# A change to a kernel

A Trainium2 kernel in raw Bass for eight cores. Each change is traced through the code before it is run; then its result is given, and at the end why.

## The inputs

From the reference program:

~~~python
D_MODEL = 1024
BATCH = 1
SEQ = 1024
DEPTH = 1
DEC_BATCH = 8
DEC_SEQ = 16
PAST_LEN = 512
CHUNK = 64
PLE_DIM = 256
EPS = 1e-6
N_BRANCH = 3
SC_WIDTH = D_MODEL
SC_KERNEL = 3
SSM_INNER = 2 * D_MODEL
SSM_HEAD_DIM = 64
SSM_HEADS = SSM_INNER // SSM_HEAD_DIM
SSM_GROUPS = 4
SSM_STATE = 128
SSM_CONV = 4
SSM_CONV_DIM = SSM_INNER + 2 * SSM_GROUPS * SSM_STATE
CF_WIDTH = D_MODEL
CF_KERNEL = 31
FF_DIM = 2816
FF_KERNEL = 3
OFF_SC = N_BRANCH * D_MODEL
OFF_Z = OFF_SC + 3 * SC_WIDTH
OFF_XBC = OFF_Z + SSM_INNER
OFF_DT = OFF_XBC + SSM_CONV_DIM
OFF_CF = OFF_DT + SSM_HEADS
N_IN = OFF_CF + 2 * CF_WIDTH
kernel_name = "hybrid_streaming_encoder_step"
~~~

The reference program's inputs, by name, type and shape, before any split over the cores:

~~~text
x_prompt: float32 [1, 1024, 1024]
x_sample: float32 [8, 16, 1024]
p_prompt: float32 [1, 1, 1024, 256]
p_sample: float32 [1, 8, 16, 256]
state_short_conv: float32 [1, 8, 2, 1024]
state_ssm_conv: float32 [1, 8, 3, 3072]
state_ssm: float32 [1, 8, 32, 64, 128]
state_cf_conv: float32 [1, 8, 30, 1024]
state_ffn_conv: float32 [1, 8, 2, 5632]
g_mix: float32 [1, 1024]
w_in: float32 [1, 1024, 13344]
sc_conv_w: float32 [1, 3, 1024]
w_sc_out: float32 [1, 1024, 1024]
ssm_conv_w: float32 [1, 4, 3072]
ssm_conv_b: float32 [1, 3072]
ssm_dt_bias: float32 [1, 32]
ssm_a_log: float32 [1, 32]
ssm_d: float32 [1, 32]
ssm_norm_g: float32 [1, 2048]
w_ssm_out: float32 [1, 2048, 1024]
cf_conv_w: float32 [1, 31, 1024]
cf_conv_b: float32 [1, 1024]
cf_ln_g: float32 [1, 1024]
cf_ln_b: float32 [1, 1024]
w_cf_out: float32 [1, 1024, 1024]
w_o: float32 [1, 1024, 1024]
g_ffn: float32 [1, 1024]
w_up: float32 [1, 1024, 5632]
ff_conv_w: float32 [1, 3, 5632]
ff_conv_b: float32 [1, 5632]
w_down: float32 [1, 2816, 1024]
g_ple: float32 [1, 1024]
w_ple_gate: float32 [1, 1024, 1024]
w_ple_proj: float32 [1, 256, 1024]
g_final: float32 [1024]
~~~

## The kernel

This version passes the check below. Parts that the changes do not touch are left out, as marked.

~~~python
from contextlib import ExitStack
import numpy as np
import concourse.bass as bass
from concourse import mybir
F32 = mybir.dt.float32
F32R = mybir.dt.float32r
ALU = mybir.AluOpType
ACT = mybir.ActivationFunctionType
NCORES = 8
P = 128
D = 1024
TP = 1024
TS = 16
KD = D // P
HEADS, HD, GROUPS, NST = 32, 64, 4, 128
HG = HEADS // GROUPS
INNER = HEADS * HD
XJ = INNER // P
XBC = INNER + 2 * GROUPS * NST
FF = 2816
FK = FF // P
PLE = 256
EPS = 1e-6
OFF_SC = 3 * D
OFF_Z = OFF_SC + 3 * D
OFF_XBC = OFF_Z + INNER
OFF_DT = OFF_XBC + XBC
OFF_CF = OFF_DT + HEADS
MAIN = TP // NCORES
FAR, NEAR = 28, 4
T = FAR + TS + NEAR + MAIN
M = TS + NEAR + MAIN
SM = TS + NEAR
NM = NEAR + MAIN
PRE = TP - MAIN
NPT = PRE // P
CK, SK, XK, FFK = 31, 3, 4, 3
CFW = CK - 1 + TS + FAR + NEAR + MAIN
CFO = CFW - (CK - 1)
SCW = SK - 1 + M
FFW = FFK - 1 + M
W = TS + PRE + NM
WC = W // 3
WB = -(-W // P)
XH = XK - 1
CW = XH + M
CBW = XH + TS + XH + NM
DT_BLOCKS = [M + PRE] + list(range(SM, M + PRE, P))
LATE = 2
WARM = 12
TAB = {}
# ... lines 52 to 58 left out
NTAB = _col
SB, SR = 32, 3 * 32
CST = {"ident": 0, "tri": P, "aft": 2 * P, "tri0": 3 * P, "aft0": 3 * P + SB, "msk": 3 * P + SB + SR,
       "mskx": 3 * P + SB + SR + 2}
NCST = CST["mskx"] + 2 * P
OST = {"cf": 0, "sc": KD * 2 * (CK - 1), "xbc": KD * 2 * (CK - 1) + KD * 4, "ff": KD * 2 * (CK - 1) + KD * 4 + 24 * 6}
NOST = OST["ff"] + 2 * FK * 4
# ... lines 66 to 91 left out
UNITS = make_units()
NU = len(UNITS)
UNIT = {(k, m): n for n, (k, m, _) in enumerate(UNITS)}
TILES = [(n, i, nk, sum(t[:i])) for n, (_, _, t) in enumerate(UNITS) for i, nk in enumerate(t)]
NT = len(TILES)
LAST_TILE = {n: q for q, (n, _, _, _) in enumerate(TILES)}
FIRST_TILE = {n: LAST_TILE[n] - len(UNITS[n][2]) + 1 for n in range(NU)}
U_PRE, U_POST, U_DT = UNIT["B", 0], UNIT["z", 0], UNIT["dt", 0]
NR, NH = 8, 2
def count_by(engine_of, n):
    seen, out = {}, []
    for q in range(n):
        e = engine_of(q)
        seen[e] = seen.get(e, 0) + 1
        out.append(seen[e])
    return out
def late(n):
    return UNITS[n][0] in ("cfg", "cfa") and UNITS[n][1] < LATE
def evac_engine(n):
    kind = UNITS[n][0]
    if kind in ("B", "dt", "x"):
        return "prefix"
    if kind == "cfg":
        return "dve" if late(n) else "act"
    return "act" if kind in ("C", "sc_c", "z", "ga", "gc", "gb", "pp") else "dve"
EVAC_COUNT = count_by(evac_engine, NU)
def p_lo_engine(k):
    return "pool" if k in (1, 4) else "dve"
P_LO_COUNT = count_by(p_lo_engine, KD)
CF_PARTS = 4
def conv_unit(ci):
    return UNIT["C", ci] if ci < 4 else UNIT["B", ci - 4] if ci < 8 else UNIT["x", ci - 8]
def make_schedule():
    after = [[] for _ in range(NU)]
    mid = [[] for _ in range(NU)]
    def place(n, lag, step):
        after[min(n + lag, NU - 1)].append(step)
# ... lines 129 to 146 left out
                place(n, 0, ("sc_u", m))
        if kind == "C":
            place(n, 0, ("cE", m))
            place(n, 0, ("cT", m))
            place(n, 1, ("cS", m))
    for k in range(KD):
        place(5 + 4 * (k // 2), k % 2, ("p_sq", k))
    place(20, 0, ("p_mean",))
    place(22, 0, ("p_rstd",))
    for k in range(KD):
        place(25 + 3 * k // 2, 0, ("p_lo", k))
    for k in range(KD):
        place(22 + 3 * k // 2, 0, ("p_n", k))
    place(U_PRE - 5, 0, ("split", U_PRE))
    place(U_PRE - 4, 0, ("split", U_PRE + 1))
    for n in range(U_PRE, U_POST):
        kind, m, _ = UNITS[n]
        i = n - U_PRE
        if kind == "dt":
            place(n, 0, ("dt_raw",))
            place(n, 0, ("XT", 0))
            place(n, 0, ("split", n + 2))
            continue
        ci = {"B": 4 + m, "x": 8 + m}[kind]
        if kind == "x" and m >= 1 or kind == "B" and m >= 2 or (kind, m) == ("x", 0):
            place(n, 0, ("XT", ci - 5))
        place(n, 0, ("cE", ci))
# ... lines 174 to 187 left out
    for n in range(U_POST, NU):
# ... lines 189 to 200 left out
        if kind == "pg":
            place(n, 0, ("gate", m))
            place(n, 1, ("h_sq", kind, m))
    for step, o in ((("XH", XJ - 2), 2), (("ln_sum", 0), 2), (("ln_mean",), 3), (("XT", XJ + GROUPS - 1), 4), (("XH", XJ - 1), 5),
                    (("ln_sum", 1), 5), (("ln_var",), 6), (("S_b",), 7), (("S_x0",), 9), (("S_e0h", 0), 11), (("S_e0h", 1), 13),
                    (("S_e0",), 15), (("S_m0a",), 17), (("S_xr",), 20), (("S_m0h", 0), 19), (("S_m0h", 1), 21), *((("S_m0c", p), (12, 14, 16, 18, 20, 22, 23, 24)[p]) for p in range(8)),
                    (("S_m0b",), 24),
                    (("S_hhg",), 27), (("S_hh",), 27), (("S_hsg",), 30), (("S_hs",), 30),
                    (("S_r1", 0), 31), (("S_e1h", 0), 32), (("S_e1h", 1), 33), (("S_e1",), 33), (("S_x1",), 35), (("S_da", 0), 37),
                    (("S_r1", 1), 37), (("S_da", 1), 39), (("S_r1", 2), 39), (("S_db", 0), 40), (("S_da", 2), 42), (("S_r1", 3), 42),
                    (("S_g2", 0), 42), (("S_db", 1), 43), (("S_gs", 0), 43), (("S_da", 3), 45), (("S_g2", 1), 45), (("S_db", 2), 46),
                    (("S_gs", 1), 46), (("S_gn", 0), 47), (("S_db", 3), 48), (("S_go", 0), 48), (("S_gn", 1), 48), (("S_g2", 2), 48),
                    (("S_gs", 2), 49), (("S_go", 1), 50), (("S_g2", 3), 50), (("S_gn", 2), 51), (("S_gs", 3), 51), (("S_go", 2), 52),
                    (("S_gn", 3), 53), (("S_go", 3), 54), (("S_hm",), 55)):
        place(U_POST, o, step)
    for m in range(KD):
        place(UNIT["z", 4], m + 1, ("ln_out", m))
    place(UNIT["wo", KD - 1], 1, ("norm_h", 0))
    place(UNIT["dn", KD - 1], 1, ("norm_h", 1))
    s = []
    for n in range(NU):
        if U_PRE <= n < U_POST:
            s.append(("U", n, 0))
            s += mid[n]
# ... lines 225 to 231 left out
SCHEDULE = make_schedule()
STAT = {"norm_w": 0, "norm_p": 1, "ln_mean": 2, "ln_var": 3, "norm_h0": 4, "norm_h1": 5, "final": 6}
XT_LAST = XJ + GROUPS
class Own:
    def __init__(self, eng, sem):
        self.eng, self.sem, self.n = eng, sem, 0
    def mark(self, ins):
        ins.then_inc(self.sem, 1)
        self.n += 1
    def wait(self, but=0):
        self.eng.wait_ge(self.sem, self.n - but)
    def do(self, ins):
        self.mark(ins)
        self.wait()
def build(nc, A, O):
    with ExitStack() as ctx:
        sems = {}
        def S(name):
            if name not in sems:
                sems[name] = ctx.enter_context(nc.semaphore(name))
            return sems[name]
        top = [(nc.sbuf_base + 63) // 64 * 64]
        def at(name, cols, offset, dt=F32):
            assert offset + cols * 4 <= nc.sbuf_usable_end, (name, offset + cols * 4, nc.sbuf_usable_end)
            return nc.alloc_sbuf_tensor_at(name, [P, cols], dt, offset=offset)
        where = {}
        def take(name, cols, dt=F32):
            where[name] = top[0]
            top[0] += -(-cols * 4 // 32) * 32
            return at(name, cols, where[name], dt)
        w_at = top[0]
        w_raw = [take(f"w_raw{s}", D) for s in range(NR)]
        w_lo = [at(f"w_lo{s}", D, w_at + s * D * 4, F32R) for s in range(NR)]
# ... lines 265 to 278 left out
        h_win = take("h_win", INNER)
        ya_op = take("ya_op", KD * M)
        region = top[0]
        xp = take("xp", KD * W)
        p_lo = at("p_lo", KD * W, where["xp"], F32R)
# ... lines 284 to 297 left out
        dt_r, da_sum = (at(n, nd, where["h_win"] + i * nd * 4) for i, n in enumerate(("dt_r", "da_sum")))
        dec = at("dec", NPT * HEADS, where["x_dec"])
        assert top[0] <= nc.sbuf_usable_end
        top[0] = region
# ... lines 302 to 304 left out
        zs, ys = take("zs", XJ * M), take("ys", XJ * M)
        sq_v = at("sq_v", KD * CFO, where["ys"])
        h_str = take("h_str", INNER)
        behind = top[0]
        xdt1, e_main = take("xdt1", INNER), take("e_main", INNER)
        r1 = take("r1", HG * P)
        r1h, r1l = at("r1h", HG * P, where["r1"], F32R), take("r1l", HG * P, F32R)
        lm = [take(f"lm{b}", HG * P) for b in range(2)]
        r0, lm0 = at("r0", HEADS * SM, where["xdt1"], F32R), at("lm00", HEADS * SM, where["xdt1"] + 4096)
        xdt0, xdd0 = at("xdt0", INNER, where["e_main"]), at("xdd0", INNER, where["r1"])
        xr0 = take("xr0", INNER, F32R)
        x_rep, b_rep = at("x_rep", XJ * SR, where["yc_op"]), at("b_rep", GROUPS * SR, where["yc_op"] + XJ * SR * 4)
        assert XJ * SR + GROUPS * SR <= 2 * KD * M and where["wo_op"] == where["yc_op"] + KD * M * 4
        aft_r, aft0_r, da_h, da_l = take("aft_r", P, F32R), take("aft0_r", SB, F32R), take("da_h", HEADS), take("da_l", HEADS)
        da0_r = take("da0_r", HEADS)
        assert where["lm0"] == where["r1l"] + HG * P * 4 and where["r1l"] == where["r1"] + HG * P * 4
        yb_op = take("yb_op", XJ * M)
        bt1, bt0s, bt0h = take("bt1", GROUPS * P), take("bt0s", GROUPS * P, F32R), take("bt0h", GROUPS * P, F32R)
# ... lines 323 to 333 left out
        sq_h, pp_s = take("sq_h", KD * M), take("pp_s", KD * M)
# ... lines 335 to 339 left out
        PS = ctx.enter_context(nc.psum_tensor("PS", [P, 8, 512], F32))
        def flat(b0, nb, rows=P):
            return PS[0:rows, b0:b0 + nb, :].rearrange("p b n -> p (b n)")
        def tcol(name, i):
            return tab[:, TAB[name] + i:TAB[name] + i + 1]
        def chunk(t, k, w, lo=0, hi=None):
            return t[:, k * w + lo:k * w + (w if hi is None else hi)]
        def h_m(k):
            return chunk(h_res, k, T, FAR)
        def by_head(ap, n):
            return ap.rearrange("p (h n) -> p h n", h=n)
        def thirds(ap):
            return ap.rearrange("p (c n) -> p c n", c=3)
        def halves(ap):
            return ap.rearrange("p (b n) -> p b n", b=2)
        def width(n):
            return T if UNITS[n][0] in ("cfg", "cfa") else CW if UNITS[n][0] == "C" else M
        def bank(n):
            return n % 4 if n < U_PRE else (n - U_POST + 3) % 4
        def slot(n):
            return PS[:, bank(n), 0:width(n)]
        def slot_p(n, rows=P):
            b = 3 * ((n - U_PRE) % 2)
            return PS[0:rows, b:b + 3, 0:WC]
        def c_(name, w, rows=P):
            return cst[0:rows, CST[name]:CST[name] + w]
        ident = c_("ident", P)
        def wait_unit(eng, n):
            eng.wait_ge(S("tile_mm"), LAST_TILE[n] + 1)
        def wait_evac(eng, n):
            eng.wait_ge(S("evac_" + evac_engine(n)), EVAC_COUNT[n])
        def wait_evac_p(eng, n):
            if n == U_DT:
                eng.wait_ge(S("dt_raw"), 1)
            else:
                kind, m, _ = UNITS[n]
                eng.wait_ge(S("conv_tap"), m + (5 if kind == "B" else 9))
        def wait_glu(eng, m):
            if m < LATE:
                eng.wait_ge(S("glu"), m + 1)
            else:
                wait_evac(eng, UNIT["cfa", m])
        def win_dst(ci):
            return (c_win, ci) if ci < 4 else (b_win, ci - 4) if ci < 8 else (x_win, ci - 8)
        def conv_ch(ci):
            return 20 + ci if ci < 4 else 16 + ci - 4 if ci < 8 else ci - 8
        def conv_width(ci):
            return CBW if ci < 4 else XH + W
        def operand(n, k):
            kind = UNITS[n][0]
            if kind in ("cfg", "cfa"):
                return chunk(gx if late(n) else nf, k, T)
            if kind == "C":
                return chunk(nf, k, T, FAR - XH)
            if kind in ("ya", "yc", "yb", "wo", "dn", "pp"):
                return chunk({"ya": ya_op, "yc": yc_op, "yb": yb_op, "wo": wo_op, "dn": u_op, "pp": p_in}[kind], k, M)
            if kind in ("ua", "ub", "pg"):
                return chunk(gh, k, M)
            return chunk(nf, k, T, FAR)
        READY = {("cfg", 0): ("gx", 0), ("cfg", LATE): ("nf", 0), ("ya", 0): ("ya_op", 0), ("yc", 0): ("yc_op", 0), ("yb", 0): ("yb_op", 0),
                 ("wo", 0): ("wo_op", 0), ("ua", 0): ("gh", 0), ("dn", 0): ("u_op", 0), ("pg", 0): ("gh", KD)}
        def sg_user(kind, m):
            order = ("cfg", "sc_c", "ga", "gc")
            user = {"cfg": "cfa", "sc_c": "sc_h", "ga": "ya", "gc": "yc"}
            if m >= 2:
                return user[kind], m - 2
            i = order.index(kind)
            return (user[order[i - 1]], KD - 2 + m) if i else None
        ST_PS, ST_OUT = "stat_ps", "stat_out"
        block = ctx.enter_context(nc.Block())
        @block.sync
        def _(sp):
            half, wh = KD * T // 2, KD * P // 2
            for b in range(2):
                sp.dma_start(h_res[:, b * half:(b + 1) * half], A["xw"][:, b * half:(b + 1) * half]).then_inc(S(f"x_in{b}"), 16)
                sp.dma_start(w_raw[0][:, b * wh:(b + 1) * wh], A["w"][0, :, b * wh:(b + 1) * wh]).then_inc(S("w_in0" if b else "w_first"), 16)
            for q, (n, i, nk, k0) in enumerate(TILES):
                if q == 0:
                    continue
                if q >= NR:
                    sp.wait_ge(S("tile_mm"), q - NR + 1)
                sp.dma_start(w_raw[q % NR][:, 0:nk * P], A["w"][q, :, 0:nk * P]).then_inc(S(f"w_in{q % NR}"), 16)
                if q in (3, 7, 11, 15):
                    b = q // 4
                    sp.dma_start(xp[:, 2 * b * W:(2 * b + 2) * W], A["xp"][:, 2 * b * W:(2 * b + 2) * W]).then_inc(S(f"xp_in{b}"), 16)
                if q == 10:
                    sp.dma_start(cst[:, :], A["cst"]).then_inc(S("cst_in"), 16)
                    sp.dma_start(dt_mask[:, :], A["dt_mask"]).then_inc(S("mask_in"), 16)
                if q == FIRST_TILE[UNIT["ua", 2]]:
                    sp.wait_ge(S("hs_new"), 1)
                    sp.dma_start(O["ssm"][:, 0:INNER], h_str[:, :]).then_inc(S("out_hs"), 16)
                if q == FIRST_TILE[UNIT["ua", 6]]:
                    sp.wait_ge(S("h_end"), 1)
                    sp.dma_start(O["ssm"][:, INNER:2 * INNER], h_win[:, :]).then_inc(S("out_he"), 16)
            sp.wait_ge(S("st_ff"), 2 * FK)
            sp.wait_ge(S("st_sc"), 1)
            sp.wait_ge(S("st_cf"), 1)
            sp.wait_ge(S("st_xbc"), 24)
            sp.dma_start(O["st"][:, :], states[:, :]).then_inc(S("out_st"), 16)
            for b in range(2):
                sp.wait_ge(S("y_done"), b + 1)
                sp.dma_start(O["y"][:, 4 * b * M:(4 * b + 4) * M], y_out[:, 4 * b * M:(4 * b + 4) * M]).then_inc(S(f"out_y{b}"), 16)
            for name in ("out_hs", "out_he", "out_st", "out_y0", "out_y1"):
                sp.wait_ge(S(name), 16)
        @block.tensor
        def _(pe):
            def prefix_product(n, part):
                kind, m, _ = UNITS[n]
                i, q = n - U_PRE, FIRST_TILE[n]
                if part == 0:
                    if n == U_PRE:
                        wait_evac(pe, UNIT["C", 2])
                    elif n == U_PRE + 1:
                        wait_evac(pe, UNIT["C", 3])
                        pe.wait_ge(S("xpn"), KD)
                    else:
                        wait_evac_p(pe, n - 2)
                    pe.wait_ge(S("w_lo"), i + 1)
                for k in range(4 * part, 4 * part + 4):
                    if n == U_PRE:
                        pe.wait_ge(S("p_lo_" + p_lo_engine(k)), P_LO_COUNT[k])
                    wh, wl = w_hi[i % NH][:, k * P:(k + 1) * P], w_lo[q % NR][:, k * P:(k + 1) * P]
                    for z, (w, t) in enumerate(((wh, p_hi), (wh, p_lo), (wl, p_hi))):
                        for c in range(3):
                            last = pe.matmul(slot_p(n)[:, c, :], w, chunk(t, k, W, c * WC, (c + 1) * WC),
                                             start=k == 0 and z == 0, stop=k == KD - 1 and z == 2)
                if part == 1:
                    last.then_inc(S("tile_mm"), 1)
            def product(n):
                kind, m, sizes = UNITS[n]
                if n == U_POST:
                    wait_evac_p(pe, U_POST - 2)
                elif U_POST < n < U_POST + 4:
                    wait_evac_p(pe, U_POST - 1)
                elif n >= 4:
                    wait_evac(pe, n - 4)
                if kind == "pp" and m == 0:
                    pe.wait_ge(S("p_in"), 16)
                nk_all = sum(sizes)
                for q in range(FIRST_TILE[n], LAST_TILE[n] + 1):
                    _, _, nk, k0 = TILES[q]
                    if q == 0:
                        pe.wait_ge(S("w_first"), 16)
                    else:
                        pe.wait_ge(S(f"w_in{q % NR}"), 16 * (q // NR + 1))
                    for kk in range(nk):
                        k = k0 + kk
                        if q == 0 and kk == nk // 2:
                            pe.wait_ge(S("w_in0"), 16)
                        if (kind, m) in READY:
                            name, base = READY[kind, m]
                            pe.wait_ge(S(name), base + k + 1)
                        last = pe.matmul(slot(n), w_raw[q % NR][:, kk * P:(kk + 1) * P], operand(n, k), start=k == 0, stop=k == nk_all - 1)
                    last.then_inc(S("tile_mm"), 1)
            def mean(out, rows):
                for k, r in enumerate(rows):
                    last = pe.matmul(out, ones[:, :], r, start=(k == 0), stop=(k == len(rows) - 1))
                last.then_inc(S(ST_PS), 1)
            def per_head(rows, w, blk, col, part):
                for h in range(part * HEADS // 2, (part + 1) * HEADS // 2):
                    o = col(h // 2)
                    last = pe.matmul(o[64 * (h % 2):64 * (h % 2) + 64, :],
                                     da_tok[0:rows, blk * HEADS + h:blk * HEADS + h + 1].to_broadcast([rows, HD]), w,
                                     start=True, stop=True)
                return last
            def state_add(bt, rows, xd):
                for g in range(GROUPS):
                    last = pe.matmul(PS[:, 4 + g, :], bt[0:rows, g * P:(g + 1) * P], xd[0:rows, g * 512:(g + 1) * 512],
                                     start=True, stop=True)
                return last
# ... lines 510 to 512 left out
            for step in SCHEDULE:
# ... lines 514 to 552 left out
                elif kind == "XT":
                    n, = arg
                    pe.wait_ge(S("silu"), GROUPS + n + 1)
                    if n == 0:
                        pe.wait_ge(S("xpn"), KD)
                    elif n <= GROUPS:
                        pe.wait_ge(S("bt_evac"), n)
# ... lines 560 to 574 left out
                    for i in range(NPT):
                        last = pe.matmul(PS[:, 7, 3 * P:4 * P], b_tok[:, (i * GROUPS + g) * P:(i * GROUPS + g + 1) * P],
                                         x_dec[:, i * P:(i + 1) * P], start=(i == 0), stop=(i == NPT - 1))
                    last.then_inc(S("xh_ps"), 1)
                elif kind == "ln_mean":
                    pe.wait_ge(S("ln_sum"), 1)
                    wait_evac_p(pe, U_POST - 2)
                    mean(PS[:, 5, 0:CFO], [chunk(sq_v, k, CFO) for k in range(2)])
                elif kind == "ln_var":
                    pe.wait_ge(S("ln_sum"), 2)
                    mean(PS[:, 5, 0:CFO], [chunk(sq_v, k, CFO) for k in range(2)])
                elif kind == "S_b":
                    pe.wait_ge(S("silu"), 24)
# ... lines 588 to 620 left out
                elif kind == "S_hhg":
                    pe.wait_ge(S("m0_y"), 1)
                    pe.wait_ge(S("xr_lo"), 1)
                    state_add(bt0h, SR, xr0).then_inc(S("hh_ps"), 1)
                elif kind == "S_m0a":
                    pe.wait_ge(S("r0"), 1)
# ... lines 627 to 647 left out
                elif kind == "S_hsg":
                    pe.wait_ge(S("h_win"), 1)
                    state_add(bt0s, SR, xr0).then_inc(S("hs_ps"), 1)
                elif kind == "S_e1h":
                    part, = arg
                    pe.wait_ge(S("hs_new"), 1)
                    last = per_head(P, c_("tri", P), 1, lambda j: PS[:, 4 + j // 4, (j % 4) * P:(j % 4 + 1) * P], part)
                    if part:
                        last.then_inc(S("e1_ps"), 1)
                elif kind == "S_da":
                    g, = arg
                    pe.wait_ge(S("r1"), g + 1)
                    if g:
                        pe.wait_ge(S("da_exp"), g)
                    else:
                        pe.wait_ge(S("xdt1"), 1)
                    for r in (r1h, r1l):
                        for z in range(2):
                            last = pe.matmul(PS[:, 4 + z, :], aft_r[:, :], r[:, z * 512:(z + 1) * 512], start=r is r1h, stop=r is r1l)
                    last.then_inc(S("da_ps"), 1)
                elif kind == "S_db":
                    g, = arg
                    pe.wait_ge(S("lm"), g + 1)
                    pe.wait_ge(S("xdt1"), 1)
                    if g:
                        pe.wait_ge(S("db_y"), g)
                    for r in range(HG):
                        h = g * HG + r
                        pe.matmul(PS[64 * (r % 2):64 * (r % 2) + 64, 6, r // 2 * P:(r // 2 + 1) * P], xdt1[:, h * HD:(h + 1) * HD],
                                  lm[g % 2][:, r * P:(r + 1) * P], start=True, stop=True)
# ... lines 678 to 696 left out
                elif kind == "h_sq":
                    i, k = ("wo", "dn", "pg").index(arg[0]), arg[1]
                    if k == KD - 1:
                        if i == 0:
                            pe.wait_ge(S("h_end"), 1)
                        pe.wait_ge(S("h_sum"), (KD - 2) * (i + 1))
                        pe.matmul(PS[:, 5 + i, 0:M], ones[:, :], sq_h[:, 0:M], start=True, stop=False)
                        pe.wait_ge(S("h_sq"), KD * (i + 1))
                        pe.matmul(PS[:, 5 + i, 0:M], ones[:, :], chunk(sq_h, k, M), start=False, stop=True).then_inc(S(ST_PS), 1)
        @block.scalar
        def _(act):
            own = Own(act, S("act_own"))
            A_ = nc.scalar.activation
            def load(dst, src, name):
                act.dma_start(dst, src).then_inc(S(name), 16)
            def root_table():
                A_(unused[:, :], eps[:, :], ACT.Sqrt)
            def root(out, src, idx, scale=1.0):
                act.wait_ge(S(ST_PS), idx + 1)
                A_(out, src, ACT.Sqrt, bias=eps[:, 0:1], scale=scale).then_inc(S(ST_OUT), 1)
            load(tab[:, 0:KD], A["tab"][:, 0:KD], "g_in")
            half = KD * T // 2
            act.wait_ge(S("consts"), 1)
            root_table()
            for b in range(2):
                act.wait_ge(S(f"x_in{b}"), 16)
# ... lines 723 to 725 left out
            for step in SCHEDULE:
                kind, arg = step[0], step[1:]
                if kind == "norm_w":
                    root(rstd[:, :], PS[:, 6, 0:T], 0)
                elif kind == "p_sq":
                    k, = arg
                    act.wait_ge(S(f"xp_in{k // 2}"), 16)
                    if k >= 2:
                        act.wait_ge(S("sq_sum"), k - 1)
                    A_(sq_p[k % 2][:, :], chunk(xp, k, W), ACT.Square).then_inc(S("sq_p"), 1)
                elif kind == "p_mean":
                    act.wait_ge(S(ST_PS), 2)
                    last = WB - 1
                    rows = W - last * P
                    A_(rstd_t[:, 0:last], PS[:, 6, 0:last], ACT.Sqrt, bias=eps[:, 0:1])
                    A_(rstd_t[0:rows, last:WB], PS[0:rows, 6, last:WB], ACT.Sqrt, bias=eps[0:rows, 0:1]).then_inc(S(ST_OUT), 1)
                elif kind == "p_n":
                    k, = arg
                    act.wait_ge(S("xpn"), k + 1)
                    A_(chunk(p_hi, k, W), chunk(xp, k, W), ACT.Copy).then_inc(S("p_hi"), 1)
                elif kind == "split":
                    n, = arg
# ... lines 748 to 758 left out
                elif kind == "E" and evac_engine(arg[0]) == "act":
# ... lines 760 to 762 left out
                    if what in ("cfg", "sc_c", "ga", "gc"):
# ... lines 764 to 766 left out
                        elif user:
                            wait_evac(act, UNIT[user])
                    wait_unit(act, n)
                    dst = {"z": lambda: chunk(zs, m, M), "gb": lambda: chunk(gb, m, M), "pp": lambda: chunk(pp_s, m, M)}.get(
                        what, lambda: sg[m % 2][:, 0:w])()
                    A_(dst, slot(n), {"z": ACT.Silu, "sc_c": ACT.Copy, "pp": ACT.Copy}.get(what, ACT.Sigmoid)).then_inc(S("evac_act"), 1)
                    if (what, m) == ("pp", KD // 2 - 1):
                        root_table()
                elif kind == "E" and UNITS[arg[0]][0] == "pg":
                    n, = arg
                    m = UNITS[n][1]
                    wait_evac(act, n)
                    A_(pgt[m % 4][:, :], pgt[m % 4][:, :], ACT.Sigmoid).then_inc(S("fn_pg"), 1)
                elif kind == "E" and UNITS[arg[0]][0] in ("wo", "dn"):
                    n, = arg
                    what, m, _ = UNITS[n]
                    i = ("wo", "dn").index(what)
                    wait_evac(act, n)
                    if i:
                        act.wait_ge(S(ST_PS), STAT["norm_h0"] + i)
                    A_(chunk(sq_h, m, M), h_m(m), ACT.Square).then_inc(S("h_sq"), 1)
                    if what == "dn" and m == KD - 2:
                        root_table()
                elif kind == "E" and UNITS[arg[0]][:2] == ("yb", 0):
                    act.wait_ge(S("yb_op"), XJ)
                    load(p_in[:, :], A["p"], "p_in")
# ... lines 793 to 867 left out
                elif kind == "XH":
                    j, = arg
                    act.wait_ge(S("xh_ps"), j + 1)
                    A_(chunk(h_win, j, P), PS[:, 7, 3 * P:4 * P], ACT.Copy).then_inc(S("h_ev"), 1)
                    if j == XJ - 1:
                        act.wait_ge(S("x_dec"), XJ)
# ... lines 874 to 904 left out
                elif kind == "S_xr":
                    act.wait_ge(S("xdd0"), 1)
                    A_(xr0[0:SR, :], xdd0[0:SR, :], ACT.Copy).then_inc(S("xr_hi"), 1)
                elif kind == "S_e1":
                    act.wait_ge(S("e1_ps"), 1)
                    A_(e_main[:, :], flat(4, 4), ACT.Exp).then_inc(S("e1_act"), 1)
                elif kind == "S_da":
                    g, = arg
                    act.wait_ge(S("da_ps"), g + 1)
                    if g >= 2:
                        act.wait_ge(S("db_ps"), g - 1)
# ... lines 916 to 922 left out
                elif kind == "S_gn":
                    g, = arg
                    act.wait_ge(S("gn_ps"), g + 1)
                    if g >= 2:
                        act.wait_ge(S("yb_op"), 4 * (g - 2) + 4)
                    A_(rg[g % 2][:, :], PS[:, 4 + g % 2, 0:M], ACT.Sqrt, bias=eps[:, 0:1],
                       scale=float(D) / (INNER // GROUPS)).then_inc(S("gn_out"), 1)
                elif kind == "gate":
                    m, = arg
                    act.wait_ge(S("h_new"), m + 1)
                    if m == 0:
                        act.wait_ge(S(ST_PS), STAT["norm_h1"] + 1)
                    A_(chunk(sq_h, m, M), h_m(m), ACT.Square).then_inc(S("h_sq"), 1)
                    if m == KD - 1:
                        root_table()
                elif kind == "norm_h":
                    i, = arg
                    root(rstd[:, 0:M], PS[:, 5 + i, 0:M], STAT[f"norm_h{i}"])
                elif kind == "ff_tap":
                    half, m = arg
                    ch, s = half * FK + m, 2 * half + m % 2
                    wait_evac(act, UNIT["ub" if half else "ua", m])
                    if m >= 2:
                        act.wait_ge(S("u_op"), m - 1)
# ... lines 947 to 955 left out
        def _(pool):
            TT = nc.gpsimd.tensor_tensor
            def pre_state(ci):
                ch = conv_ch(ci)
                if ci < 2:
                    pool.wait_ge(S("sq_sum"), KD)
                else:
                    pool.wait_ge(S("conv_taps"), ci - 1)
                pool.tensor_copy(pre[ci % 2][:, 0:XH], tab[:, TAB["st_xbc"] + ch * XH:TAB["st_xbc"] + (ch + 1) * XH]).then_inc(S("pre_st"), 1)
            def ff_state(half, m):
                ch, rows = half * FK + m, FFK - 1
                pool.tensor_copy(fb[2 * half + m % 2][:, 0:rows], tab[:, TAB["st_ff"] + ch * rows:TAB["st_ff"] + (ch + 1) * rows])\
                    .then_inc(S("ff_state"), 1)
# ... lines 969 to 972 left out
            for step in SCHEDULE:
# ... lines 974 to 1013 left out
                elif kind == "E" and UNITS[arg[0]][:2] == ("sc_b", KD - 1):
                    rows = SK - 1
                    wait_evac(pool, UNIT["sc_h", KD - 1])
                    pool.wait_ge(S("sc_state"), 1)
                    dst = states[:, OST["sc"]:OST["sc"] + KD * 2 * rows].rearrange("p (k b r) -> p k b r", k=KD, b=2)
# ... lines 1019 to 1030 left out
                elif kind == "S_e0":
                    pool.wait_ge(S("dt_tok"), 1)
                    pool.wait_ge(S("cst_in"), 16)
                    pool.wait_ge(S("da_l"), 1)
                    TT(by_head(r0[0:2 * SB, :], HEADS), da0_r[0:2 * SB, :].unsqueeze(2).to_broadcast([2 * SB, HEADS, SM]),
                       c_("tri0", SM, 2 * SB).unsqueeze(1).to_broadcast([2 * SB, HEADS, SM]), ALU.mult).then_inc(S("r0"), 1)
# ... lines 1037 to 1040 left out
                elif kind == "S_m0b":
                    pool.wait_ge(S("m0b_ps"), 1)
                    TT(by_head(h_win[:, :], HEADS), by_head(h_win[:, :], HEADS),
                       ea[:, HEADS:2 * HEADS].unsqueeze(2).to_broadcast([P, HEADS, HD]), ALU.mult).then_inc(S("hh_pool"), 1)
                elif kind == "S_hh":
                    TT(by_head(h_str[:, :], HEADS), by_head(h_str[:, :], HEADS),
                       ea[:, 0:HEADS].unsqueeze(2).to_broadcast([P, HEADS, HD]), ALU.mult).then_inc(S("hs_pool"), 1)
                elif kind == "S_r1":
                    g, = arg
                    if g:
                        pool.wait_ge(S("da_ps"), g)
                    else:
                        pool.wait_ge(S("xr_lo"), 1)
                    for r, d in ((r1h, da_h), (r1l, da_l)):
                        ins = TT(by_head(r[:, :], HG), d[:, g * HG:(g + 1) * HG].unsqueeze(2).to_broadcast([P, HG, P]),
                                 c_("tri", P).unsqueeze(1).to_broadcast([P, HG, P]), ALU.mult)
                    ins.then_inc(S("r1"), 1)
                elif kind == "S_db":
                    g, = arg
                    pool.wait_ge(S("db_ps"), g + 1)
                    cols, heads = slice(g * HG * HD, (g + 1) * HG * HD), slice(g * HG, (g + 1) * HG)
                    for t, decay in ((xdt1, dec1[:, heads]), (h_win, ea[:, 2 * HEADS + g * HG:2 * HEADS + (g + 1) * HG])):
                        ins = TT(by_head(t[:, cols], HG), by_head(t[:, cols], HG), decay.unsqueeze(2).to_broadcast([P, HG, HD]), ALU.mult)
                    ins.then_inc(S("hm_pool"), 1)
                elif kind == "norm_h" and arg[0] == 0:
                    wait_unit(pool, UNIT["yb", KD - 1])
                    for half in range(2):
                        for m in range(2):
                            ff_state(half, m)
                elif kind == "ff_taps":
                    half, m = arg
                    ch, s, rows = half * FK + m, 2 * half + m % 2, FFK - 1
                    wait_evac(pool, UNIT["ub" if half else "ua", m])
                    c0 = OST["ff"] + ch * 2 * rows
                    pool.tensor_copy(states[:, c0:c0 + rows], fb[s][:, FFW - rows:FFW])
# ... lines 1076 to 1080 left out
        def _(ve):
            own = Own(ve, S("dve_own"))
            TT, STT, TSC = nc.vector.tensor_tensor, nc.vector.scalar_tensor_tensor, nc.vector.tensor_scalar
            def invert(row, idx):
                ve.wait_ge(S(ST_OUT), idx + 1)
                own.do(nc.vector.reciprocal(row, row))
            def tap(out, src, w):
                return STT(out=out, in0=src, scalar=w, in1=out, op0=ALU.mult, op1=ALU.add)
# ... lines 1089 to 1095 left out
            for step in SCHEDULE:
# ... lines 1097 to 1116 left out
                elif kind == "p_n":
                    k, = arg
                    ve.wait_ge(S("rstd_row"), 1)
                    STT(out=chunk(xp, k, W), in0=chunk(xp, k, W), scalar=tcol("g_mix", k), in1=flat(5, 3)[:, 0:W],
                        op0=ALU.mult, op1=ALU.mult).then_inc(S("xpn"), 1)
                elif kind == "p_lo" and p_lo_engine(arg[0]) == "dve":
                    k, = arg
                    ve.wait_ge(S("xpn"), k + 1)
                    ve.wait_ge(S("p_hi"), k + 1)
                    TT(chunk(p_lo, k, W), chunk(xp, k, W), chunk(p_hi, k, W).bitcast(F32), ALU.subtract)\
# ... lines 1127 to 1133 left out
                elif kind == "E" and evac_engine(arg[0]) == "dve":
# ... lines 1135 to 1142 left out
                    elif what == "sc_h":
                        wait_evac(ve, UNIT["sc_c", m])
                        ve.wait_ge(S("sc_state"), 1)
                        wait_unit(ve, n)
# ... lines 1147 to 1152 left out
                    elif what == "ya":
                        wait_evac(ve, UNIT["ga", m])
                        wait_unit(ve, n)
                        TT(chunk(acc, m, M), ps, sg[m % 2][:, 0:M], ALU.mult).then_inc(S("evac_dve"), 1)
                    elif what == "yc":
                        wait_evac(ve, UNIT["gc", m])
                        wait_unit(ve, n)
                        t = tmp[m % 2][:, :]
# ... lines 1161 to 1163 left out
                    elif what == "yb":
                        wait_evac(ve, UNIT["gb", m])
                        wait_unit(ve, n)
                        t = tmp[m % 2][:, :]
# ... lines 1168 to 1171 left out
                    elif what in ("wo", "dn"):
                        wait_unit(ve, n)
                        TT(h_m(m), h_m(m), ps, ALU.add).then_inc(S("evac_dve"), 1)
                        wait_evac(ve, n)
                        TSC(chunk(gh, m, M), h_m(m), tcol("g_ffn" if what == "wo" else "g_ple", m), None, ALU.mult).then_inc(S("gh"), 1)
                    elif what in ("ua", "ub"):
                        half = int(what == "ub")
# ... lines 1179 to 1261 left out
                elif kind == "sc_u":
                    m, = arg
                    wait_evac(ve, UNIT["sc_h", m])
                    own.do(TSC(u_buf[:, :], chunk(scb, m, SCW, 0, M), tcol("sc_w", m * SK), None, ALU.mult))
                    for t in range(1, SK):
# ... lines 1267 to 1278 left out
                elif kind == "h_sq":
                    i, k = ("wo", "dn", "pg").index(arg[0]), arg[1]
                    if 1 <= k < KD - 1:
                        ve.wait_ge(S("h_sq"), KD * i + k + 1)
                        if k > 1:
                            ve.wait_ge(S("h_sum"), (KD - 2) * i + k - 1)
                        TT(sq_h[:, 0:M], sq_h[:, 0:M], chunk(sq_h, k, M), ALU.add).then_inc(S("h_sum"), 1)
                elif kind == "S_gs":
                    g, = arg
# ... lines 1288 to 1298 left out
                elif kind == "S_b":
# ... lines 1300 to 1313 left out
                    own.do(nc.vector.tensor_copy(da0_r[0:2 * SB, :].bitcast(F32R), da_tok[0:2 * SB, 0:HEADS]))
                    TT(da0_r[SB:2 * SB, :], da_tok[SB:2 * SB, 0:HEADS], da0_r[SB:2 * SB, :], ALU.subtract).then_inc(S("da_l"), 1)
                elif kind == "S_xr":
                    mid_ = slice(SB, 2 * SB)
                    ve.wait_ge(S("xr_hi"), 1)
                    TT(xr0[mid_, :], xdd0[mid_, :], xr0[mid_, :].bitcast(F32), ALU.subtract).then_inc(S("xr_lo"), 1)
                elif kind in ("S_x0", "S_x1"):
                    rows, blk, dst, name = (SR, 0, xdt0, "x0") if kind == "S_x0" else (P, 1, xdt1, "x1")
# ... lines 1322 to 1345 left out
                elif kind == "S_da":
                    g, = arg
                    ve.wait_ge(S("da_exp"), g + 1)
                    x = by_head(lm[g % 2][:, :], HG)
                    TT(x, x, cbm1[:, g * P:(g + 1) * P].unsqueeze(1).to_broadcast([P, HG, P]), ALU.mult).then_inc(S("lm"), 1)
                elif kind == "S_db":
                    g, = arg
# ... lines 1353 to 1361 left out
                elif kind == "S_g2":
                    g, = arg
                    ve.wait_ge(S("db_y"), g + 1)
                    ve.wait_ge(S("m0_y"), 1)
                    wait_evac(ve, UNIT["z", 4 * g + 3])
                    y = ys[:, 4 * g * M:(4 * g + 4) * M]
                    TT(y, y, zs[:, 4 * g * M:(4 * g + 4) * M], ALU.mult).then_inc(S("ysz"), 1)
# ... lines 1369 to 1393 left out
                elif kind == "gate":
                    m, = arg
                    g = pgt[m % 4][:, :]
                    ve.wait_ge(S("fn_pg"), m + 1)
                    wait_evac(ve, UNIT["pp", m])
                    own.do(TT(g, g, chunk(pp_s, m, M), ALU.mult))
                    TT(h_m(m), h_m(m), g, ALU.add).then_inc(S("h_new"), 1)
                    ve.wait_ge(S("h_new"), m + 1)
                    own.mark(TSC(chunk(hgf, m, M), h_m(m), tcol("g_final", m), None, ALU.mult))
                elif kind == "final":
                    own.wait()
                    invert(rstd[:, 0:M], STAT["final"])
                    for b in range(2):
                        TT(by_head(y_out[:, 4 * b * M:(4 * b + 4) * M], 4), by_head(hgf[:, 4 * b * M:(4 * b + 4) * M], 4),
                           rstd[:, 0:M].unsqueeze(1).to_broadcast([P, 4, M]), ALU.mult).then_inc(S("y_done"), 1)
def by_channel(x):
    r, c = x.shape
    return np.ascontiguousarray(x.reshape(r, c // P, P).transpose(2, 1, 0).reshape(P, c // P * r))
# ... lines 1412 to 1426 left out
    def put(name, x):
        t[:x.shape[0], TAB[name]:TAB[name] + x.shape[1]] = x
# ... lines 1429 to 1458 left out
OUTPUTS = {"y": (P, KD * M), "ssm": (P, 2 * INNER), "st": (P, NOST)}
def kernel(**inputs):
    import concourse.bacc as bacc
    from concourse.bass_utils import run_bass_kernel_spmd
    X = {n: np.asarray(x, np.float32) for n, x in inputs.items()}
    W = {n: (x if n == "g_final" else x[0]) for n, x in X.items()
# ... lines 1465 to 1470 left out
    for c in range(NCORES):
# ... lines 1472 to 1477 left out
        arrays.append({
# ... lines 1479 to 1481 left out
            "dt_mask": np.stack([(np.tile(t[:SB], P // SB) if b == 0 else t[c0:c0 + P]) >= front for b, c0 in enumerate(DT_BLOCKS)], 1).astype(np.float32),
        })
    nc = bacc.Bacc("TRN2", target_bir_lowering=False, num_devices=NCORES)
    A = {n: nc.dram_tensor(f"in_{n}", x.shape, F32, kind="ExternalInput").ap() for n, x in arrays[0].items()}
    O = {n: nc.dram_tensor(f"out_{n}", shape, F32, kind="ExternalOutput").ap() for n, shape in OUTPUTS.items()}
# ... lines 1487 to 1489 left out
    def rows(x, n):
        return x.reshape(P, -1, n).transpose(2, 1, 0).reshape(n, -1)
    def state(name, w, n, part, core):
        x = res[core]["out_st"][:, OST[name]:OST[name] + w * 2 * n].reshape(P, w, 2, n)[:, :, part]
        return rows(np.ascontiguousarray(x).reshape(P, w * n), n)
# ... lines 1495 to 1499 left out
    sample = {name: np.stack([state(name, w, n, 1, c) for c in range(NCORES)])[None] for name, w, n in conv}
    def ssm(core, part):
        return res[core]["out_ssm"][:, part * INNER:(part + 1) * INNER].T.reshape(HEADS, HD, NST)
    prompt["ssm"] = ssm(NCORES - 1, 1)[None, None]
# ... lines 1504 to 1507 left out
~~~

## The check

Each version is built for the chip and then run in the instruction-level simulator with its race detector on. The run must end, and the outputs must be finite and agree with the reference within bounds. A version can fail by a data race, a semaphore race, a deadlock, NaN or inf, wrong values, a read of memory that it has not written, or a refusal by the build. The simulator fills memory that was never written with NaN and refuses most reads of bytes that still belong to an earlier tile.

## Change 1, to the kernel above

~~~diff
--- before.py
+++ after.py
@@ -150,13 +150,13 @@
             place(n, 0, ("cT", m))
             place(n, 1, ("cS", m))
     for k in range(KD):
-        place(5 + 4 * (k // 2), k % 2, ("p_sq", k))
-    place(20, 0, ("p_mean",))
-    place(22, 0, ("p_rstd",))
+        place(7 + 2 * k, 0, ("p_sq", k))
+    place(22, 0, ("p_mean",))
+    place(24, 0, ("p_rstd",))
     for k in range(KD):
-        place(25 + 3 * k // 2, 0, ("p_lo", k))
+        place(27 + 3 * k // 2, 0, ("p_lo", k))
     for k in range(KD):
-        place(22 + 3 * k // 2, 0, ("p_n", k))
+        place(24 + 3 * k // 2, 0, ("p_n", k))
     place(U_PRE - 5, 0, ("split", U_PRE))
     place(U_PRE - 4, 0, ("split", U_PRE + 1))
     for n in range(U_PRE, U_POST):
@@ -207,7 +207,7 @@
                     (("S_m0b",), 24),
                     (("S_hhg",), 27), (("S_hh",), 27), (("S_hsg",), 30), (("S_hs",), 30),
                     (("S_r1", 0), 31), (("S_e1h", 0), 32), (("S_e1h", 1), 33), (("S_e1",), 33), (("S_x1",), 35), (("S_da", 0), 37),
-                    (("S_r1", 1), 37), (("S_da", 1), 39), (("S_r1", 2), 39), (("S_db", 0), 40), (("S_da", 2), 42), (("S_r1", 3), 42),
+                    (("S_r1", 1), 33), (("S_da", 1), 39), (("S_r1", 2), 37), (("S_db", 0), 40), (("S_da", 2), 42), (("S_r1", 3), 39),
                     (("S_g2", 0), 42), (("S_db", 1), 43), (("S_gs", 0), 43), (("S_da", 3), 45), (("S_g2", 1), 45), (("S_db", 2), 46),
                     (("S_gs", 1), 46), (("S_gn", 0), 47), (("S_db", 3), 48), (("S_go", 0), 48), (("S_gn", 1), 48), (("S_g2", 2), 48),
                     (("S_gs", 2), 49), (("S_go", 1), 50), (("S_g2", 3), 50), (("S_gn", 2), 51), (("S_gs", 3), 51), (("S_go", 2), 52),
@@ -308,11 +308,13 @@
         behind = top[0]
         xdt1, e_main = take("xdt1", INNER), take("e_main", INNER)
         r1 = take("r1", HG * P)
-        r1h, r1l = at("r1h", HG * P, where["r1"], F32R), take("r1l", HG * P, F32R)
+        take("r1l", HG * P, F32R)
         lm = [take(f"lm{b}", HG * P) for b in range(2)]
         r0, lm0 = at("r0", HEADS * SM, where["xdt1"], F32R), at("lm00", HEADS * SM, where["xdt1"] + 4096)
         xdt0, xdd0 = at("xdt0", INNER, where["e_main"]), at("xdd0", INNER, where["r1"])
         xr0 = take("xr0", INNER, F32R)
+        r1h, r1l = ([at(f"{n}{b}", HG * P, at_ + i * HG * P * 4, F32R) for b, at_ in enumerate((where["r1"], where["xr0"]))]
+                    for i, n in enumerate(("r1h", "r1l")))
         x_rep, b_rep = at("x_rep", XJ * SR, where["yc_op"]), at("b_rep", GROUPS * SR, where["yc_op"] + XJ * SR * 4)
         assert XJ * SR + GROUPS * SR <= 2 * KD * M and where["wo_op"] == where["yc_op"] + KD * M * 4
         aft_r, aft0_r, da_h, da_l = take("aft_r", P, F32R), take("aft0_r", SB, F32R), take("da_h", HEADS), take("da_l", HEADS)
@@ -355,11 +357,11 @@
         def width(n):
             return T if UNITS[n][0] in ("cfg", "cfa") else CW if UNITS[n][0] == "C" else M
         def bank(n):
-            return n % 4 if n < U_PRE else (n - U_POST + 3) % 4
+            return n % 4 if n < U_PRE else (n - U_POST) % 4
         def slot(n):
             return PS[:, bank(n), 0:width(n)]
         def slot_p(n, rows=P):
-            b = 3 * ((n - U_PRE) % 2)
+            b = 4 if n == U_PRE else 3 * ((n - U_PRE - 1) % 2)
             return PS[0:rows, b:b + 3, 0:WC]
         def c_(name, w, rows=P):
             return cst[0:rows, CST[name]:CST[name] + w]
@@ -419,18 +421,20 @@
                 if q >= NR:
                     sp.wait_ge(S("tile_mm"), q - NR + 1)
                 sp.dma_start(w_raw[q % NR][:, 0:nk * P], A["w"][q, :, 0:nk * P]).then_inc(S(f"w_in{q % NR}"), 16)
-                if q in (3, 7, 11, 15):
-                    b = q // 4
-                    sp.dma_start(xp[:, 2 * b * W:(2 * b + 2) * W], A["xp"][:, 2 * b * W:(2 * b + 2) * W]).then_inc(S(f"xp_in{b}"), 16)
-                if q == 10:
+                if 6 <= q < 6 + 2 * KD and q % 2 == 0:
+                    b = (q - 6) // 2
+                    sp.dma_start(chunk(xp, b, W), A["xp"][:, b * W:(b + 1) * W]).then_inc(S(f"xp_in{b}"), 16)
+                if q == 21:
                     sp.dma_start(cst[:, :], A["cst"]).then_inc(S("cst_in"), 16)
                     sp.dma_start(dt_mask[:, :], A["dt_mask"]).then_inc(S("mask_in"), 16)
-                if q == FIRST_TILE[UNIT["ua", 2]]:
-                    sp.wait_ge(S("hs_new"), 1)
-                    sp.dma_start(O["ssm"][:, 0:INNER], h_str[:, :]).then_inc(S("out_hs"), 16)
-                if q == FIRST_TILE[UNIT["ua", 6]]:
-                    sp.wait_ge(S("h_end"), 1)
-                    sp.dma_start(O["ssm"][:, INNER:2 * INNER], h_win[:, :]).then_inc(S("out_he"), 16)
+                for b in range(4):
+                    lo, hi = b * INNER // 4, (b + 1) * INNER // 4
+                    if q == FIRST_TILE[U_POST + 40 + 3 * b]:
+                        sp.wait_ge(S("hs_new"), 1)
+                        sp.dma_start(O["ssm"][:, lo:hi], h_str[:, lo:hi]).then_inc(S("out_hs"), 16)
+                    if q == FIRST_TILE[UNIT["ua", 1 + 3 * b]]:
+                        sp.wait_ge(S("h_end"), 1)
+                        sp.dma_start(O["ssm"][:, INNER + lo:INNER + hi], h_win[:, lo:hi]).then_inc(S("out_he"), 16)
             sp.wait_ge(S("st_ff"), 2 * FK)
             sp.wait_ge(S("st_sc"), 1)
             sp.wait_ge(S("st_cf"), 1)
@@ -439,7 +443,9 @@
             for b in range(2):
                 sp.wait_ge(S("y_done"), b + 1)
                 sp.dma_start(O["y"][:, 4 * b * M:(4 * b + 4) * M], y_out[:, 4 * b * M:(4 * b + 4) * M]).then_inc(S(f"out_y{b}"), 16)
-            for name in ("out_hs", "out_he", "out_st", "out_y0", "out_y1"):
+            for name in ("out_hs", "out_he"):
+                sp.wait_ge(S(name), 4 * 16)
+            for name in ("out_st", "out_y0", "out_y1"):
                 sp.wait_ge(S(name), 16)
         @block.tensor
         def _(pe):
@@ -448,11 +454,12 @@
                 i, q = n - U_PRE, FIRST_TILE[n]
                 if part == 0:
                     if n == U_PRE:
+                        pe.wait_ge(S("xpn"), KD)
+                    elif n == U_PRE + 1:
                         wait_evac(pe, UNIT["C", 2])
-                    elif n == U_PRE + 1:
-                        wait_evac(pe, UNIT["C", 3])
-                        pe.wait_ge(S("xpn"), KD)
                     else:
+                        if n == U_PRE + 2:
+                            wait_evac(pe, UNIT["C", 3])
                         wait_evac_p(pe, n - 2)
                     pe.wait_ge(S("w_lo"), i + 1)
                 for k in range(4 * part, 4 * part + 4):
@@ -467,9 +474,9 @@
                     last.then_inc(S("tile_mm"), 1)
             def product(n):
                 kind, m, sizes = UNITS[n]
-                if n == U_POST:
+                if U_POST <= n < U_POST + 3:
                     wait_evac_p(pe, U_POST - 2)
-                elif U_POST < n < U_POST + 4:
+                elif n == U_POST + 3:
                     wait_evac_p(pe, U_POST - 1)
                 elif n >= 4:
                     wait_evac(pe, n - 4)
@@ -578,7 +585,7 @@
                     last.then_inc(S("xh_ps"), 1)
                 elif kind == "ln_mean":
                     pe.wait_ge(S("ln_sum"), 1)
-                    wait_evac_p(pe, U_POST - 2)
+                    wait_evac_p(pe, U_POST - 1)
                     mean(PS[:, 5, 0:CFO], [chunk(sq_v, k, CFO) for k in range(2)])
                 elif kind == "ln_var":
                     pe.wait_ge(S("ln_sum"), 2)
@@ -661,9 +668,9 @@
                         pe.wait_ge(S("da_exp"), g)
                     else:
                         pe.wait_ge(S("xdt1"), 1)
-                    for r in (r1h, r1l):
+                    for i, r in enumerate((r1h[g % 2], r1l[g % 2])):
                         for z in range(2):
-                            last = pe.matmul(PS[:, 4 + z, :], aft_r[:, :], r[:, z * 512:(z + 1) * 512], start=r is r1h, stop=r is r1l)
+                            last = pe.matmul(PS[:, 4 + z, :], aft_r[:, :], r[:, z * 512:(z + 1) * 512], start=i == 0, stop=i == 1)
                     last.then_inc(S("da_ps"), 1)
                 elif kind == "S_db":
                     g, = arg
@@ -729,7 +736,7 @@
                     root(rstd[:, :], PS[:, 6, 0:T], 0)
                 elif kind == "p_sq":
                     k, = arg
-                    act.wait_ge(S(f"xp_in{k // 2}"), 16)
+                    act.wait_ge(S(f"xp_in{k}"), 16)
                     if k >= 2:
                         act.wait_ge(S("sq_sum"), k - 1)
                     A_(sq_p[k % 2][:, :], chunk(xp, k, W), ACT.Square).then_inc(S("sq_p"), 1)
@@ -777,6 +784,8 @@
                     m = UNITS[n][1]
                     wait_evac(act, n)
                     A_(pgt[m % 4][:, :], pgt[m % 4][:, :], ACT.Sigmoid).then_inc(S("fn_pg"), 1)
+                    if m == KD - 1:
+                        root_table()
                 elif kind == "E" and UNITS[arg[0]][0] in ("wo", "dn"):
                     n, = arg
                     what, m, _ = UNITS[n]
@@ -929,12 +938,12 @@
                        scale=float(D) / (INNER // GROUPS)).then_inc(S("gn_out"), 1)
                 elif kind == "gate":
                     m, = arg
+                    if m == KD - 1:
+                        continue
                     act.wait_ge(S("h_new"), m + 1)
                     if m == 0:
                         act.wait_ge(S(ST_PS), STAT["norm_h1"] + 1)
                     A_(chunk(sq_h, m, M), h_m(m), ACT.Square).then_inc(S("h_sq"), 1)
-                    if m == KD - 1:
-                        root_table()
                 elif kind == "norm_h":
                     i, = arg
                     root(rstd[:, 0:M], PS[:, 5 + i, 0:M], STAT[f"norm_h{i}"])
@@ -1047,11 +1056,13 @@
                        ea[:, 0:HEADS].unsqueeze(2).to_broadcast([P, HEADS, HD]), ALU.mult).then_inc(S("hs_pool"), 1)
                 elif kind == "S_r1":
                     g, = arg
-                    if g:
-                        pool.wait_ge(S("da_ps"), g)
+                    if g >= 2:
+                        pool.wait_ge(S("da_ps"), g - 1)
+                    elif g:
+                        pool.wait_ge(S("hs_ps"), 1)
                     else:
                         pool.wait_ge(S("xr_lo"), 1)
-                    for r, d in ((r1h, da_h), (r1l, da_l)):
+                    for r, d in ((r1h[g % 2], da_h), (r1l[g % 2], da_l)):
                         ins = TT(by_head(r[:, :], HG), d[:, g * HG:(g + 1) * HG].unsqueeze(2).to_broadcast([P, HG, P]),
                                  c_("tri", P).unsqueeze(1).to_broadcast([P, HG, P]), ALU.mult)
                     ins.then_inc(S("r1"), 1)
@@ -1399,6 +1410,9 @@
                     own.do(TT(g, g, chunk(pp_s, m, M), ALU.mult))
                     TT(h_m(m), h_m(m), g, ALU.add).then_inc(S("h_new"), 1)
                     ve.wait_ge(S("h_new"), m + 1)
+                    if m == KD - 1:
+                        ve.wait_ge(S("h_sq"), KD * 3 - 1)
+                        TT(chunk(sq_h, m, M), h_m(m), h_m(m), ALU.mult).then_inc(S("h_sq"), 1)
                     own.mark(TSC(chunk(hgf, m, M), h_m(m), tcol("g_final", m), None, ALU.mult))
                 elif kind == "final":
                     own.wait()
~~~

### Trace

1. Inventory, in diff order.
 - `make_schedule`: `p_sq` k moves to 7+2k, `p_mean` to 22, `p_rstd` to 24, `p_n` to 24+3k//2, `p_lo` to 27+3k//2; `S_r1` 1, 2, 3 move to offsets 33, 37, 39.
 - Allocation: `r1h`, `r1l` become lists of two, the second pair over `xr0`.
 - `bank` and `slot_p`: post units start at bank 0; U_PRE takes banks 4-6, the next unit 0-2, then 3-5, alternating.
 - SP: `xp` in eight DMAs on `xp_in0..7`; `cst` and `dt_mask` at q=21; `h_str` and `h_win` stores in four pieces each; final waits of 64.
 - PE: waits in `prefix_product`, `product`, `ln_mean`; `S_da` indexes the lists.
 - ACT: `xp_in{k}`; `root_table` moves; the last `gate` square is dropped.
 - Pool: `S_r1` waits. DVE: the last square, waiting on `h_sq`.

2. The `xp` loads. q=6,8,...,20 give b=0..7, and each moves W columns of its own chunk. ACT waits `xp_in{k}` at 16 before the square of chunk k, one DMA per semaphore, so 16 means landed. Could SP and ACT block each other? The DMA for k follows tile 6+2k, which needs `tile_mm` >= 2k-1 (from 1 at k=1 up to 13 at k=7). ACT reaches that square only after step 7+2k of the schedule, so the tiles needed belong to units before it. No cycle. The later `p_n` read is behind `rstd_row`, which follows the squares and mean.

3. Prefix statistics order. `p_sq` 7 falls at 21, `p_mean` at 22, `p_rstd` at 24 and then `p_n` 0 at 24, placed after it. `p_n` 7 is at 34, `p_lo` 0 at 27 and `p_lo` 7 at 37, so every `p_lo` k follows its `p_n` k. `split` for U_PRE sits at U_PRE-5. The `sq_p` pair is still released by `sq_sum` >= k-1. Pool's calls to `pre_state`, waiting `sq_sum` at KD, are in left-out lines; no guess is made about them.

4. `cst` at q=21 is issued once `tile_mm` >= 14. The visible Pool reader has `pool.wait_ge(S("cst_in"), 16)`. The `p_rstd` code is not printed; its step at 24 comes later than tile 14's product, so a wait there can be met.

5. PSUM for the first prefix product. Does U_PRE in banks 4-6 overwrite the broadcast `flat(5, 3)` that DVE reads in `p_n`? Each `p_n` increments `xpn`, and the product now opens with `pe.wait_ge(S("xpn"), KD)`, so all eight reads are complete. The statistics in bank 6 were read by ACT before those steps. Unit U_PRE+1 writes 0-2 behind the evacuation of C2; U_PRE+2 writes 3-5 behind C3 plus `wait_evac_p` of U_PRE, which held 4 and 5; U_PRE+3 writes 0-2 behind U_PRE+1. From there each unit waits for the one two before it, the same banks.

6. Bank 6 was outside the old prefix banks, so might `XT` write there while B0 is still being read? Its destination line is left out, but `XT` 0 waits `silu` >= GROUPS+0+1 = 5. The four C channels give 4 and B0 gives the fifth, whose SiLU follows the conv that consumed its PSUM. That wait separates the two even if bank 6 is shared.

7. The end of the prefix. Units are 4 B, 1 dt and 16 x, so 21; the last has i=20, (20-1)%2=1, banks 3-5, and i=19 has banks 0-2. Post units U_POST, +1, +2 use 0, 1, 2 and wait for U_POST-2; U_POST+3 uses bank 3 and waits for U_POST-1. U_POST+4 returns to bank 0 behind the evacuation of U_POST. `ln_mean` writes bank 5, held by the last prefix unit, and now waits `wait_evac_p(pe, U_POST - 1)`. That wait, `conv_tap` at 15+9=24, was formerly made at U_POST+1 already, so offset 3 adds no cycle.

8. The second `r1` pair. HG*P=1024 columns, 4096 bytes; `xr0` has 2048 columns, 8192 bytes. `r1h1` takes its first half and `r1l1` its second, an exact fit. The first pair stays at `r1` and the kept `take("r1l", ...)`, so the adjacency assertion holds and space does not grow. All four are F32R, as the matmul operands were.

9. Does Pool overwrite `xr0` under its readers? PE reads it in `S_hhg` and `S_hsg`. `S_r1` 1 waits `hs_ps` >= 1, attached to the last matmul of `S_hsg`; the Trainium skill's TensorE page states that MATMULs complete in program order, so `S_hhg` is done too. ACT and DVE accesses end at `xr_lo`, which Pool waited for at g=0. Rows 96-127 had only earlier-phase tenants, behind the same engines' queues.

10. Rotation: g=2 waits `da_ps` >= 1, releasing pair 0; g=3 waits `da_ps` >= 2, releasing pair 1. PE waits `r1` >= g+1, and g%2 names the same pair on both sides. `S_da` 1 needs `da_exp` 1 from ACT and `r1` 2, neither behind Pool's g=2 wait. `S_r1` 3 at offset 39 waits for `S_da` 1 at 39, which needs nothing from it. Start is on i==0 for both halves, stop on i==1.

11. `xr0` bytes now live until `S_da` 3. Whether a left-out allocation reuses them sooner cannot be seen; the printed takes put `aft_r` and later tensors after it. This stays an unseen residue, not a finding.

12. Output stores. `hs_new` is waited for after the first tile of U_POST+40 has been issued; the state add is at offset 30 and depends on earlier tiles. `h_end` follows `S_hm` at 55, before `ua` 1. Four DMAs share each semaphore, but the only printed wait is for 64, the sum of all increments, so no partial completion can meet it. Column ranges of 512 tile INNER.

13. The last square. `h_sq` has 8+8+7=23 increments from ACT; DVE waits KD*3-1=23 and then makes it 24, which PE awaits. Could the write hit chunk 7 while PE still reads the `dn` square? ACT waits for norm_h1's `stat_ps` at gate 0 before its later increments, so reaching 23 carries that order. `h_m(7)` is protected by the `h_new` wait at 8. ACT's gate 6 needs `h_new` 7, made before DVE reaches gate 7, so neither engine blocks the other. DVE's own `h_sq` 6 step also needs 23 only. The operands are one SBUF tensor read twice, legal on VectorE.

14. `root_table` after the last Sigmoid only writes `unused`; the `continue` skips a branch whose one other effect was the dropped square.

15. Weighing: no printed line leaves an access unordered or a wait unmet. The riskiest new access is Pool's write of `r1h[1]` and `r1l[1]` over `xr0`, closed by `pool.wait_ge(S("hs_ps"), 1)`; next is U_PRE in banks 4-6, closed by the `xpn` wait. What remains is in unseen lines. The forecast is that the version passes.

Verdict before the run: it passes the check (chance of passing: 86 in 100).

### Result

The version passed the check. It also gave the right result on a Trainium2 chip.

## Why change 1 passed

A near version failed with a data race:

~~~text
PsumBankConflict: PSUM bank conflict (core 0): PE WRITE(PS) and the earlier Activation READ(PS) both use PSUM bank 3, partitions 0-31, and nothing orders them: the earlier instruction is Activation instruction #71 and engine PE is only synchronized with Activation instructions through #65.
Prior Instruction I-5256 : ACT Activation out=[dt.float32@pre1_97_set+22:[[1047, 128], [1, 132]]] in=[dt.float32@PS_set+1555:[[4096, 128], [1, 132]], 0, 1, 0] func=ActivationFunctionType.Copy  update:S[evac_act]++1
[cut]
~~~

From that version to this one:

~~~diff
--- before.py
+++ after.py
@@ -358,9 +358,9 @@
             return T if UNITS[n][0] in ("cfg", "cfa") else CW if UNITS[n][0] == "C" else M
         def bank(n):
-            return n % 4 if n < U_PRE else (n - U_POST + 3) % 4
+            return n % 4 if n < U_PRE else (n - U_POST) % 4
         def slot(n):
             return PS[:, bank(n), 0:width(n)]
         def slot_p(n, rows=P):
-            b = 4 if n == U_PRE else 3 * ((n - U_PRE) % 2)
+            b = 4 if n == U_PRE else 3 * ((n - U_PRE - 1) % 2)
             return PS[0:rows, b:b + 3, 0:WC]
         def c_(name, w, rows=P):
@@ -475,7 +475,7 @@
             def product(n):
                 kind, m, sizes = UNITS[n]
-                if n == U_POST:
+                if U_POST <= n < U_POST + 3:
                     wait_evac_p(pe, U_POST - 2)
-                elif U_POST < n < U_POST + 4:
+                elif n == U_POST + 3:
                     wait_evac_p(pe, U_POST - 1)
                 elif n >= 4:
@@ -586,5 +586,5 @@
                 elif kind == "ln_mean":
                     pe.wait_ge(S("ln_sum"), 1)
-                    wait_evac_p(pe, U_POST - 2)
+                    wait_evac_p(pe, U_POST - 1)
                     mean(PS[:, 5, 0:CFO], [chunk(sq_v, k, CFO) for k in range(2)])
                 elif kind == "ln_var":
~~~

The place most easily broken is the hand-over of bank 3 from the last C unit to the prefix products. In the passing version `slot_p` uses `3 * ((n - U_PRE - 1) % 2)`, so U_PRE+1 writes banks 0-2 after `wait_evac(pe, UNIT["C", 2])`. U_PRE+2 writes banks 3-5 and first executes `wait_evac(pe, UNIT["C", 3])`.

The near version had `3 * ((n - U_PRE) % 2)`. U_PRE+1 therefore started at bank 3 with only the C2 wait; the waits in `prefix_product` are not among the differing lines.

The message fits. The earlier read starts at PS+1555, which is 3*512+19, and covers 132 columns into `pre1`. XH+TS is 19 and NM is 132, so it is a C unit's copy out of bank 3, with an odd channel as target. The printed message does not name the PE instruction, but the code does. Of the odd C units, C1 comes before C2, which U_PRE+1 has waited for, so the read is C3's. U_PRE+1 is also the only prefix unit that the near version puts on bank 3 ahead of the C3 wait.

The rule comes from the message and the Trainium skill's PSUM page: accesses by two engines to one bank and quadrant must be ordered. The shift of `bank` by three, the waits in `product` and the `ln_mean` wait carry the new bank order on to the post units.

U_PRE itself, in banks 4-6, is closed by `pe.wait_ge(S("xpn"), KD)`.

The trace in hindsight. Step 5 decided it: U_PRE+1 takes banks 0-2 behind C2 and U_PRE+2 takes 3-5 behind C3. Step 7 carries the banks to the post units, and its counts recompute: 21 prefix units, `conv_tap` at 24. Steps 9 and 13 also hold: `hs_ps` guards `xr0`, and 8+8+7 is 23.



Step 3 leaves the Pool `pre_state` calls, step 4 the `p_rstd` wait, step 6 the `XT` destination and step 11 any reuse of the `xr0` bytes to left-out lines. Step 9's words on rows 96-127 are partly a guess. The pass settles these doubts for the simulator; the chip's right result is one run and proves no ordering.

To carry over. When a rotation of PSUM banks is shifted, match each unit's new banks with the last readers of those banks, and check that the waits placed before that unit cover them, here C3 for bank 3.
